# A change to a kernel

A Trainium2 kernel in raw Bass. Each change is traced through the code before it is run; then its result is given, and at the end why.

## The inputs

From the reference program:

~~~python
D_MODEL = 2048
BATCH = 1
SEQ = 512
DEPTH = 1
DEC_BATCH = 8
DEC_SEQ = 8
PAST_LEN = 512
PAGE_SIZE = 128
N_HEADS = 8
HEAD_DIM = 128
D_ATT = N_HEADS * HEAD_DIM
N_KV_HEADS = 2
GROUP = N_HEADS // N_KV_HEADS
IDX_HEADS = 16
IDX_DIM = 64
TOPK_MAX = 256
D_CONV = 1024
CONV_WIDTH = 31
N_META = 16
Q_BLOCK = 128
N_BRANCH = 2
DEEPNORM_ALPHA = (2.0 * DEPTH) ** 0.25
DEEPNORM_BETA = (8.0 * DEPTH) ** -0.25
LN_EPS = 1e-5
NEG = -1e30
IN_SPLITS = (D_ATT, N_KV_HEADS * HEAD_DIM, N_KV_HEADS * HEAD_DIM, IDX_HEADS * IDX_DIM, IDX_DIM,
             IDX_HEADS, D_ATT, 2 * D_CONV, D_CONV, N_BRANCH * D_MODEL)
D_IN = sum(IN_SPLITS)
kernel_name = 'dsa_conformer_gated_hybrid_step'
_drawn_inputs = setup_inputs
def setup_inputs(seed: int = 0) -> dict:
    key = jax.random.key(seed)
    ks = jax.random.split(key, 24)
    n_pages = PAST_LEN // PAGE_SIZE
    n_used = DEC_BATCH * n_pages
    n_phys = (n_used * 5 + 3) // 4
    f32 = jnp.float32
    nrm = lambda k, s: jax.random.normal(k, s, f32)
    page_table = jax.random.permutation(ks[6], n_phys)[:n_used].reshape(DEC_BATCH, n_pages).astype(jnp.int32)
    return {
        'x_prompt': nrm(ks[0], (BATCH, SEQ, D_MODEL)),
        'x_sample': nrm(ks[1], (DEC_BATCH, DEC_SEQ, D_MODEL)),
        'cache_k': nrm(ks[2], (n_phys, PAGE_SIZE, N_KV_HEADS, HEAD_DIM)),
        'cache_v': nrm(ks[3], (n_phys, PAGE_SIZE, N_KV_HEADS, HEAD_DIM)),
        'cache_idx_k': nrm(ks[4], (n_phys, PAGE_SIZE, IDX_DIM)),
        'state_conv': 0.5 * nrm(ks[5], (DEC_BATCH, CONV_WIDTH - 1, D_CONV)),
        'page_table': page_table,
        'meta_tokens': nrm(ks[7], (N_META, D_MODEL)),
        'w_in': nrm(ks[8], (D_MODEL, D_IN)) * D_MODEL ** -0.5,
        'ln_idx_g': 1.0 + 0.05 * nrm(ks[9], (IDX_DIM,)),
        'ln_idx_b': 0.02 * nrm(ks[10], (IDX_DIM,)),
        'w_dw': nrm(ks[11], (CONV_WIDTH, D_CONV)) * CONV_WIDTH ** -0.5,
        'b_dw': 0.02 * nrm(ks[12], (D_CONV,)),
        'ln_conv_g': 1.0 + 0.05 * nrm(ks[13], (D_CONV,)),
        'ln_conv_b': 0.02 * nrm(ks[14], (D_CONV,)),
        'w_att_out': nrm(ks[15], (D_ATT, D_MODEL)) * (D_ATT ** -0.5 * DEEPNORM_BETA),
        'w_conv_out': nrm(ks[16], (D_CONV, D_MODEL)) * (D_CONV ** -0.5 * DEEPNORM_BETA),
        'w_o': nrm(ks[17], (D_MODEL, D_MODEL)) * (D_MODEL ** -0.5 * DEEPNORM_BETA),
        'ln_post_g': 1.0 + 0.05 * nrm(ks[18], (D_MODEL,)),
        'ln_post_b': 0.02 * nrm(ks[19], (D_MODEL,)),
    }
def setup_inputs(seed=0):
    import zlib
    import numpy as np
    out = dict(_drawn_inputs(seed))
    spreads = {}
    factors = {'b_dw': 8.0, 'ln_conv_g': 8.0, 'ln_conv_b': 47.727, 'ln_post_b': 2.917, 'cache_k': 2.939}
    for name, (base, spread) in spreads.items():
        noise = np.random.default_rng([zlib.crc32(name.encode()), seed]).standard_normal(out[name].shape)
        drawn = base * np.exp(spread * noise) if base else spread * noise
        out[name] = __import__('jax').numpy.asarray(drawn.astype(out[name].dtype))
    for name, factor in factors.items():
        out[name] = (out[name] * factor).astype(out[name].dtype)
    return out
~~~

## The kernel

This version passes the check below. Parts that the changes do not touch are left out, as marked.

~~~python
from contextlib import ExitStack
import concourse.bass as bass
import numpy as np
from concourse import mybir
F32 = mybir.dt.float32
F32R = mybir.dt.float32r
I32 = mybir.dt.int32
ALU = mybir.AluOpType
ACT = mybir.ActivationFunctionType
AX_X = mybir.AxisListType.X
ds = bass.ds
P = 128
D = 2048
SEQ = 512
META = 16
LP = SEQ + META
DB = 8
DS = 8
PAST = 512
PAGES = PAST // P
HEADS, DH, KVH = 8, 128, 2
GROUP = HEADS // KVH
IH, IDIM = 16, 64
DC = 1024
CW = 31
TAIL = CW - 1
ALPHA = 2.0 ** 0.25
EPS = 1e-5
TOK = LP + DB * DS
HALF = TOK // 2
OUTT = slice(META, TOK)
OUTW = TOK - META
OUTH = OUTW // 2
YROWS = [P, P, P, P, OUTW - 4 * P]
IQ0 = P
IQW = TOK - IQ0
KC = D // P
TILES = 5
ROWS = [P, P, P, P, TOK - 4 * P]
LAST = LP - 4 * P
LS = PAST + DS
CUT = dict(q=0, kv=1024, iq=1536, ik=2560, za=2640, ga=3664, gb=4688, zc=5712, gt=6736)
MASKED = -3.0e38
TAKEN = -3.4e38
BETWEEN = -3.2e38
FAR = -1.0e32
PAD = 8
TOP_P = min(256, SEQ // 4)
TOP_S = min(256, LS // 4)
EXT = TAIL + LP
UW = EXT + DB * (TAIL + DS)
N_KV, N_IK, N_IQ, N_Q, N_GT, N_ZA, N_CU, N_Z2, N_G2, N_BR, N_WO = 0, 4, 5, 13, 21, 45, 47, 71, 77, 85, 101
# ... lines 53 to 56 left out
N_END = 117
C_OF = N_IQ
GT1 = N_ZA - N_GT
C_ID, C_TRI, C_DIV, C_SLOPE, C_PAD, C_NEW, C_DIV2, C_END = 0, 128, 256, 264, 267, 275, 291, 307
E_DIST, E_DIST4, E_REP, E_END = 0, LP, 2 * LP, 2 * LP + 3 * P
# ... lines 62 to 82 left out
        at = 4 * P + r if r < LAST else PAST + (r - LAST) % DS
        e[r, E_DIST4:E_DIST4 + LP] = k - at
    for half in range(2):
# ... lines 86 to 105 left out
LANDED = landed_after()
def build(nc, x_prompt, x_sample, cache_k, cache_v, cache_idx_k, state_conv, page_table,
# ... lines 108 to 114 left out
    def at(name, shape, dt, offset):
        return nc.alloc_sbuf_tensor_at(name, shape, dt, offset=base + offset)
    XB = KC * TOK * 4
# ... lines 118 to 124 left out
    BL = KC * P * 4
# ... lines 126 to 128 left out
    B0 = W0 + 6 * BL
    HB = 8 * TOK * 4
    xn = at("xn", [P, KC, TOK], F32, B0)
    qT = at("qT", [P, 8, TOK], F32, B0)
    iqT = at("iqT", [P, 8, TOK], F32, B0 + HB)
    zc = at("zc", [P, 8, TOK], F32, B0 + HB)
# ... lines 135 to 148 stand in the diff
    kv = at("kv", [P, TILES, 2 * KVH * DH], F32, R0 + 7104)
    v_new = at("v_new", [DS, DB // 2, KVH * DH], F32, R0 + 7104)
    scores_s = at("scores_s", [P, KVH, LP], F32, R0 + 13120)
    S0 = R0 + 17344
    bias_w = [P, 2 * P, 3 * P, 4 * P, PAD + LP]
    bias_at = [0, P, 3 * P, 6 * P, 10 * P]
    bias = at("bias", [P, sum(bias_w)], F32, S0)
    scores = at("scores", [P, 2, LP], F32, S0 + 7264)
    ikiw = at("ikiw", [P, TILES, IDIM + IH], F32, S0 + 11488)
    tmp_gate = at("tmp_gate", [P, 2, OUTW], F32, S0 + 7264)
# ... lines 159 to 164 stand in the diff
    q_new = at("q_new", [P, KVH, DB, GROUP * DS], F32, S0)
    pT_new = at("pT_new", [DS, 2, P], F32, R0 + 5248)
    U = at("U", [P, 8, UW], F32, R0)
    tmp_lin = at("tmp_lin", [P, 2, TOK], F32, R0 + 27584)
    tmp_tanh = at("tmp_tanh", [P, 2, TOK], F32, R0 + 27584 + 4736)
# ... lines 170 to 174 left out
    both_gates = at("both_gates", [P, KC, 2 * OUTW], F32, B0)
    gate0, gate1 = both_gates[:, :, 0:OUTW], both_gates[:, :, OUTW:]
    M0 = B0 + 2 * XB
    cst = at("cst", [P, C_END], F32, M0)
    ones = at("ones", [P, P], F32, M0 + 1248)
# ... lines 180 to 186 stand in the diff
    state = at("state", [P, 2, DC], F32, M0 + 3488)
    c_acc = at("c_acc", [P, TOK], F32, M0 + 3488)
    c_sum = at("c_sum", [P, TOK], F32, M0 + 3488 + 2368)
    c_rstd = at("c_rstd", [P, TOK], F32, M0 + 3488 + 4736)
    tailT = at("tailT", [P, 8, TAIL + DB * DS], F32, M0 + 3488 + 4736)
    yst = at("yst", [P, TILES, 24], F32, M0 + 3488 + 4736)
    m_tmp = at("m_tmp", [P, 2, OUTW], F32, M0 + 3488)
    ident = cst[:, C_ID:C_ID + P]
# ... lines 195 to 197 left out
    wcol = small[:, 48:56]
# ... lines 199 to 207 left out
    wcol_last = small[:, 125:127]
    with ExitStack() as ctx:
        ps_t = ctx.enter_context(nc.psum_tensor("ps", [P, 8 * 512], F32))
        ps = ps_t[:, :].rearrange("p (b n) -> p b n", b=8)
        def sem(name):
            return ctx.enter_context(nc.semaphore(name))
# ... lines 214 to 218 left out
        consts2_here = sem("consts2_here")
# ... lines 220 to 224 left out
        block_used = sem("block_used")
# ... lines 226 to 229 left out
        kv_ready = sem("kv_ready")
        ikiwT_ready = sem("ikiwT_ready")
        ikiw_out = sem("ikiw_out")
        ikiw_ready = sem("ikiw_ready")
        ik_var = sem("ik_var")
        ik_std = sem("ik_std")
        ik_ready = sem("ik_ready")
        tile_taken = sem("tile_taken")
        turned = sem("turned")
        turned_taken = sem("turned_taken")
# ... lines 240 to 246 stand in the diff
        sums_out = sem("sums_out")
        q_cleared = sem("q_cleared")
        last_scored = sem("last_scored")
        dw_out = sem("dw_out")
        dwT_ready = sem("dwT_ready")
        bias_ready = sem("bias_ready")
# ... lines 253 to 324 left out
        idx_stored = sem("idx_stored")
        iq_new_ready = sem("iq_new_ready")
# ... lines 327 to 336 left out
        O_NEW = [GROUPS + 4, GROUPS + 6]
        PAIRS = GT1 // 2
        assert PAIRS == O_NEW[1]
        HEAD_UNITS = 3 * IH
        STEPS = HEAD_UNITS // 2
# ... lines 342 to 349 stand in the diff
            return 2 if i < TILES - 1 else 4
        def units(s):
            i, h0, nh = groups[s]
            per = nh // 4
# ... lines 354 to 360 left out
        def _(sp):
# ... lines 362 to 370 left out
            def load_tile(n, c0, buf):
                buffer_free(n)
                sp.dma_start(raw[:, buf, :].rearrange("p (k c) -> p k c", k=KC),
                             w_cols(c0).rearrange("(k p) c -> p k c", p=P)).then_inc(raw_here[buf], 16)
            def load_tiles(n0, count, c0, c1=None):
                with sp.Fori(0, count // 2) as i:
                    if c1 is None:
                        load_tile(n0 + i * 2, c0 + i * 256, n0 % 2)
                        load_tile(n0 + 1 + i * 2, c0 + P + i * 256, (n0 + 1) % 2)
                    else:
                        load_tile(n0 + i * 2, c0 + i * P, n0 % 2)
                        load_tile(n0 + 1 + i * 2, c1 + i * P, (n0 + 1) % 2)
# ... lines 383 to 393 left out
            sp.dma_start(cst[:, :], consts).then_inc(consts_here, 16)
# ... lines 395 to 398 left out
            sp.dma_start(raw[:, 0, 0:KC * 80].rearrange("p (k c) -> p k c", k=KC),
                         w_cols(CUT["ik"], width=80).rearrange("(k p) c -> p k c", p=P)).then_inc(raw_here[0], 16)
# ... lines 401 to 408 left out
            def page(b, n):
                return sp.value_load(pages[0:1, b * PAGES + n:b * PAGES + n + 1], min_val=0,
                                     max_val=cache_k.shape[0] - 1)
            def load_idx(b):
                half = slice(64 * (b % 2), 64 * (b % 2) + 64)
# ... lines 414 to 422 stand in the diff
            sp.wait_ge(iw_stored, 16)
            for h in range(IH):
                p0 = 64 * (h % 2) + DS * (h // 2)
                sp.dma_start(wcol[p0:p0 + DS, :], iw_dram[LAST:ROWS[4], h:h + 1].rearrange("(b t) o -> t (b o)", t=DS),
                             allow_slow_non_contiguous=True).then_inc(wcol_here, 16)
            for j in range(IH // 2):
                sp.dma_start(wcol_last[LAST * j:LAST * (j + 1), :], iw_dram[0:LAST, 2 * j:2 * j + 2]
                             ).then_inc(wcol_here, 16)
            load_tile(N_Q, CUT["q"], N_Q % 2)
            sp.wait_ge(kv_ready, TILES)
            for t in range(4):
                for c, o in ((0, k_prompt), (1, v_prompt)):
                    sp.dma_start(o[0, t * P:(t + 1) * P].rearrange("t g d -> t (g d)"),
                                 kv[:, t, 256 * c:256 * c + 256]).then_inc(stored, 16)
                    stores[0] += 1
            for c, o, s in ((0, k_prompt, k_sample), (1, v_prompt, v_sample)):
                sp.dma_start(o[0, 4 * P:LP].rearrange("t g d -> t (g d)"),
                             kv[0:LAST, 4, 256 * c:256 * c + 256]).then_inc(stored, 16)
                sp.dma_start(s.rearrange("b t g d -> (b t) (g d)"),
                             kv[LAST:ROWS[4], 4, 256 * c:256 * c + 256]).then_inc(stored, 16)
                stores[0] += 2
            kv_stores = stores[0]
            sp.wait_ge(ik_ready, TILES)
            for t in range(4):
                sp.dma_start(idx_k_prompt[0, t * P:(t + 1) * P, :], ik_norm[:, t, 0, :]).then_inc(idx_stored, 16)
# ... lines 448 to 460 stand in the diff
                        v = page(4 * half + b, n)
                        sp.dma_start(vpage[:, b, n, :], cache_v[ds(v, 1)].rearrange("a t g d -> (a t) (g d)")
                                     ).then_inc(vpage_here, 16)
            def load_k(k, some=range(4)):
                half, g = divmod(k, KVH)
                for b4 in some:
                    for n in range(PAGES):
                        v = page(4 * half + b4, n)
                        sp.dma_start(kTs[:, b4, n * P:(n + 1) * P],
                                     cache_k[ds(v, 1), g].rearrange("a d t -> (a d) t")).then_inc(kTs_here, 16)
# ... lines 471 to 478 left out
            sp.wait_ge(bias_ready, TILES)
# ... lines 480 to 559 left out
        def _(pool):
            steps = [0]
            def link(ins):
                steps[0] += 1
                ins.then_inc(pool_step, 1)
                pool.wait_ge(pool_step, steps[0])
            def split_lo(n, buf, width=KC * P):
                pool.wait_ge(hi_ready, n + 1)
                nc.gpsimd.tensor_tensor(wlo[:, buf, 0:width], raw[:, buf, 0:width],
                                        whi[:, buf, 0:width].bitcast(F32), ALU.subtract).then_inc(lo_ready, 1)
# ... lines 570 to 576 left out
                                        ).then_inc(first_lo if k < 3 else lo_ready, 1)
            for n in range(1, N_IK):
                split_lo(n, n % 2)
            split_lo(N_IK, 0, KC * 80)
# ... lines 581 to 587 stand in the diff
                for b in range(2):
                    split_lo(N_Q + 2 + b + i * 2, (N_Q + b) % 2)
            split_lo(N_ZA, N_ZA % 2)
            def silu_za(n, j):
                pool.wait_ge(tile_taken, n - C_OF + 3)
# ... lines 593 to 597 left out
                nc.gpsimd.tensor_tensor(q, q, t, ALU.mult).then_inc(za_used, 1)
            def silu_zc(n, j):
                pool.wait_ge(tile_taken, n - C_OF + 3)
# ... lines 601 to 603 left out
                nc.gpsimd.tensor_tensor(lin, t, lin, ALU.add).then_inc(zc_done, 1)
# ... lines 605 to 632 left out
            src, dst = (N_END - 1) % 2, N_END % 2
# ... lines 634 to 639 left out
        def _(act):
            def split_hi(n, buf, landed, width=KC * P, first=False):
                act.wait_ge(raw_here[buf], landed)
                if not first:
                    act.wait_ge(block_used, n - 1)
                nc.scalar.activation(whi[:, buf, 0:width], raw[:, buf, 0:width], ACT.Copy).then_inc(hi_ready, 1)
            def tile_ps(b, width=OUTH):
                return ps[:, 2 * b:2 * b + 2, 0:width]
            def pairs(a):
                return a.rearrange("p (h t) -> p h t", h=2)
            def flat(a, j, cols=OUTT):
                return pairs(a[:, j, cols]) if isinstance(j, int) else \
                    a[:, ds(j, 1), cols].rearrange("p a (h t) -> p (a h) t", h=2)
            def each_pair(n0, count, take):
                with act.Fori(0, count // 2) as i:
                    for b in range(2):
                        n = n0 + b
                        split_hi(n + 1 + i * 2, (n + 1) % 2, LANDED[n + 1] + i * 16)
                        act.wait_ge(block_used, n + 1 + i * 2)
                        take(i, b)
            for k in range(KC):
                act.wait_ge(x_here[min(k, 3 + k // 4)], 16)
                nc.scalar.activation(xhi[:, k, :], xn[:, k, :], ACT.Copy).then_inc(xhi_ready, 1)
# ... lines 663 to 672 left out
            for t in range(TILES):
                if t < 4:
                    act.wait_ge(kv_out, t + 1)
                else:
                    act.wait_ge(block_used, N_IK)
                nc.scalar.activation(kv[0:ROWS[t], t, :], ps[0:ROWS[t], t, :], ACT.Copy).then_inc(kv_ready, 1)
            act.wait_ge(kv_ready, TILES)
            act.sem_inc(tile_taken, 2)
            split_hi(5, 1, LANDED[5])
            act.wait_ge(block_used, N_IK + 1)
            nc.scalar.activation(pairs(ikiwT[:, :]), ps[0:80, 5:7, 0:HALF], ACT.Copy).then_inc(ikiwT_ready, 1)
# ... lines 684 to 740 stand in the diff
                nc.scalar.activation(pairs(tmp_gate[:, b, :]), tile_ps(b), ACT.Tanh, scale=0.5).then_inc(tile_taken, 1)
                act.wait_ge(tile_taken, N_GT - C_OF + b + 3 + i * 2)
                act.dma_start(gates[i * 2 + b], tmp_gate[:, b, :]).then_inc(gate_stored[b], 16)
            def before_pair(s):
                if 1 <= s <= GROUPS:
# ... lines 746 to 748 left out
                    for k in range(4):
                        act.wait_ge(pT_out, 4 * (s - 1) + k + 1)
                        if nh == 8:
                            src, dst = [a.rearrange("p (u t) -> p u t", u=2)[:, :, 0:(i + 1) * P]
                                        for a in (ps[:, 4 + k, :], pT[:, k, :])]
                        else:
                            src, dst = [a[:, 0:(i + 1) * P] for a in (ps[:, 4 + k, :], pT[:, k, :])]
                        nc.scalar.activation(dst, src, ACT.Copy).then_inc(pT_ready, 1)
                if s == O_LAST:
                    act.wait_ge(last_pT_out, 1)
                    nc.scalar.activation(pT[:, 0, :], ps[:, 5, :], ACT.Copy)
                    nc.scalar.activation(pT[0:LAST, 1, 0:P], ps[0:LAST, 6, 0:P], ACT.Copy).then_inc(last_pT_ready, 1)
# ... lines 761 to 766 left out
            def exps(s):
                if s < GROUPS:
                    n = (groups[s][0] + 1) * P
                    for j, (h, count, k, off) in enumerate(units(s)):
                        act.wait_ge(max_ready, count + 1)
                        nc.scalar.activation(probs[:, k, off:off + n], probs[:, k, off:off + n], ACT.Exp,
                                             bias=neg_max[:, j:j + 1], accum_out=exp_sum[:, j:j + 1]
# ... lines 774 to 778 left out
                if s in (S_NEW[1], S_NEW[3]):
                    half = S_NEW.index(s) // 2
                    for g in range(KVH):
                        act.wait_ge(s_max, 2 * half + g + 1)
                        nc.scalar.activation(scores_s[:, g, 0:LS], scores_s[:, g, 0:LS], ACT.Exp,
                                             bias=neg_max[:, g:g + 1], accum_out=exp_sum[:, g:g + 1]).then_inc(s_exp, 1)
# ... lines 785 to 841 left out
            def normed(j):
# ... lines 843 to 846 left out
                nc.scalar.activation(tmp_lin[:, b, META:LP], U[:, j, TAIL + META:EXT], ACT.Identity,
                                     scale=half_g[:, j:j + 1], bias=half_b[:, j:j + 1])
                nc.scalar.activation(tmp_lin[:, b, LP:TOK].rearrange("p (b t) -> p b t", b=DB),
                                     sample_cols(U, j)[:, :, TAIL:], ACT.Identity,
                                     scale=half_g[:, j:j + 1], bias=half_b[:, j:j + 1]).then_inc(lin_ready, 1)
# ... lines 852 to 891 left out
            for r in range(16):
# ... lines 893 to 898 left out
                elif n + 1 < N_END:
                    src, dst = (n + 1) % 2, n % 2
# ... lines 901 to 907 left out
                for t in {1: (0, 1), 2: (2, 3), 3: (4,)}.get(r, ()):
                    rows = YROWS[t]
                    nc.scalar.mul(y[0:rows, t, :], y[0:rows, t, :], ALPHA).then_inc(y_scaled, 1)
            for i, t in enumerate(Y_ORDER):
                rows = YROWS[t]
# ... lines 913 to 915 left out
        def _(dve):
            steps = [0]
            def link(ins):
                steps[0] += 1
                ins.then_inc(dve_step, 1)
                dve.wait_ge(dve_step, steps[0])
# ... lines 922 to 927 left out
            dve.wait_ge(ikiw_ready, 2)
# ... lines 929 to 934 left out
            nc.vector.tensor_scalar(var, var, EPS, None, ALU.add).then_inc(ik_var, 1)
            dve.wait_ge(ik_std, 1)
            link(nc.vector.reciprocal(rs, rs))
            for t in range(TILES):
                r = ROWS[t]
                a = ik_norm[0:r, t, 0, :]
                link(nc.vector.tensor_scalar(a, ikiw[0:r, t, 0:IDIM], mv[0:r, 2 * t:2 * t + 1], rs[0:r, t:t + 1],
                                             ALU.subtract, ALU.mult))
                link(nc.vector.tensor_tensor(a, a, idx_gb[0:r, 0, :], ALU.mult))
                link(nc.vector.tensor_tensor(a, a, idx_gb[0:r, 1, :], ALU.add))
                nc.vector.tensor_copy(ik_norm[0:r, t, 1, :], a).then_inc(ik_ready, 1)
# ... lines 946 to 958 stand in the diff
            def gather(j):
                nc.vector.tensor_copy(iq_last[:, LAST * j:LAST * (j + 1)], iqT[:, j, 4 * P:LP])
                for par in range(2):
                    new = iqT[64 * par:64 * par + 64, j, LP:TOK].rearrange("p (b o t) -> p o b t", o=2, t=DS)
                    for odd in range(2):
# ... lines 964 to 972 stand in the diff
                    nc.vector.tensor_scalar(sc(i), src, w, None, ALU.mult).then_inc(relu_used, 1)
# ... lines 974 to 991 stand in the diff
                    nc.vector.max(top8[0:rows, :], sc(i)).then_inc(topk_step, 1)
                    dve.wait_ge(topk_step, done + 1 + r * 2)
                    nc.vector.memset(wait_carrier, 0.0)
# ... lines 995 to 1011 stand in the diff
            nc.vector.tensor_copy(q_last[:, :].rearrange("p (h t) -> p h t", h=HEADS), qT[:, :, 4 * P:LP]
                                  ).then_inc(q_last_ready, 1)
            for s in range(GROUPS + 1):
                if s >= 1:
# ... lines 1016 to 1245 left out
        def _(pe):
            mm = nc.tensor.matmul
# ... lines 1248 to 1287 left out
            def one_tile(n0, b, i=0, **cols):
                n = n0 + b
                block_ready(n + i * 2)
                pe.wait_ge(tile_taken, n - C_OF + 1 + i * 2)
                if isinstance(n0, int) and N_CU <= n < N_G2 and kind_at(n)[0] in ("ga", "gb"):
                    cols = dict(t0=0, width=HALF)
                tile_block(n % 2, 2 * b, **cols).then_inc(block_used, 1)
            def tile_pair(n0, i, **cols):
                for b in range(2):
                    one_tile(n0, b, i, **cols)
            def tiles(n0, count, **cols):
                turns = count // 4
                if turns:
                    with pe.Fori(0, turns) as i:
                        tile_pair(n0, i * 2, **cols)
                        tile_pair(n0 + 2, i * 2, **cols)
                if count % 4:
                    tile_pair(n0 + 4 * turns, 0, **cols)
            for n in range(2):
# ... lines 1307 to 1318 left out
                ins.then_inc(block_used, 1)
# ... lines 1320 to 1324 left out
            for k in range(KC):
                for m, (b, x) in enumerate(((0, xhi), (0, xlo), (1, xhi))):
                    for half in range(2):
                        ins = mm(ps[0:80, 5 + half, 0:HALF], w[b][:, k, :], x[:, k, half * HALF:(half + 1) * HALF],
                                 start=(k == 0 and m == 0), stop=(k == KC - 1 and m == 2))
            ins.then_inc(block_used, 1)
            pe.wait_ge(consts_here, 16)
            pe.wait_ge(dw_here, 16 * 6)
            for j in range(8):
# ... lines 1334 to 1405 stand in the diff
                    mm(ps[32 * b4:32 * b4 + 32, 4 + g, :], q_new[:, g, 4 * half + b4, :], kTs[:, b4, :],
                       start=True, stop=True)
                for b4 in range(4):
                    b = 4 * half + b4
                    mm(ps[32 * b4:32 * b4 + 32, 6, DS * g:DS * g + DS], q_new[:, g, b, :],
                       kT[:, g, LP + DS * b:LP + DS * b + DS], start=True, stop=True).then_inc(s_logits, 1)
            def before_pair(s):
# ... lines 1413 to 1421 left out
                if s == O_LAST:
# ... lines 1423 to 1425 left out
                    nc.tensor.transpose(ps[0:LAST, 6, 0:P], probs_last[:, 4 * P:LP], ident).then_inc(last_pT_out, 1)
# ... lines 1427 to 1433 left out
            def within_pair(s):
# ... lines 1435 to 1452 left out
                if s == S_LAST:
                    pe.wait_ge(q_last_ready, 1)
                    pe.wait_ge(o_taken, GROUPS)
                    for g in range(KVH):
                        rows = slice(64 * g, 64 * g + 64)
# ... lines 1458 to 1460 left out
                    s4 = bias[0:r, bias_at[4] + PAD:bias_at[4] + PAD + LP]
# ... lines 1462 to 1474 left out
                if s in O_NEW:
# ... lines 1476 to 1479 left out
                    for g in range(KVH):
# ... lines 1481 to 1485 left out
                        for b4 in range(4):
                            rows = slice(32 * b4, 32 * b4 + 32)
                            ins = mm(ps[rows, 7, out], pT_new[:, g, rows], v_new[:, b4, v], start=False, stop=True)
                    ins.then_inc(s_o_out, 1)
                if s in S_NEW:
# ... lines 1491 to 1498 left out
                    if k % 2 == 0:
                        r = ROWS[4]
                        s4 = bias[0:r, bias_at[4] + PAD:bias_at[4] + PAD + LS]
# ... lines 1502 to 1616 left out
~~~

## The check

Each version is built for the chip and then run in the instruction-level simulator with its race detector on. The run must end, and the outputs must be finite and agree with the reference within bounds. A version can fail by a data race, a semaphore race, a deadlock, NaN or inf, wrong values, a read of memory that it has not written, or a refusal by the build. The simulator fills memory that was never written with NaN and refuses most reads of bytes that still belong to an earlier tile.

## Change 1, to the kernel above

~~~diff
--- before.py
+++ after.py
@@ -135,14 +135,12 @@
     vpage = at("vpage", [P, 4, PAGES, 2 * DH], F32, B0 + HB)
     dist_c = at("dist_c", [P, 2 * LP], F32, B0 + HB)
     rep_c = at("rep_c", [P, 3 * P], F32, B0 + HB + 16384)
-    idx_kT = at("idx_kT", [P, DB // 2, PAST], F32, B0)
-    w_sel = at("w_sel", [P, DB, ROWS[4]], F32, B0 + 8192)
-    ik_norm = at("ik_norm", [P, TILES, 2, IDIM], F32, B0 + 10752)
+    idx_kT = at("idx_kT", [P, DB // 2, PAST], F32, B0 + HB + 4224)
+    relus = at("relus", [P, 8, 4 * P], F32, B0)
     dw_rows = at("dw_rows", [CW + 3, DC], F32, B0 + 13312)
     idx_gb = at("idx_gb", [P, 2, IDIM], F32, B0 + 17408)
     R0 = B0 + 2 * HB
     kT = at("kT", [P, KVH, TOK], F32, R0)
-    ikT2 = at("ikT2", [P, LP], F32, B0 + 13312)
     ik_new = at("ik_new", [P, DB * DS], F32, R0 + 4736)
     iq_last = at("iq_last", [P, IH // 2 * LAST], F32, R0 + 5248)
     w_last = at("w_last", [P, 2, ROWS[4]], F32, R0 + 5760)
@@ -159,6 +157,8 @@
     pT = at("pT", [P, GROUP, 4 * P], F32, S0 + 12000)
     bias_s = at("bias_s", [P, LP], F32, S0 + 2048)
     ikiwT = at("ikiwT", [IDIM + IH, TOK], F32, S0 + 17184)
+    ikT2 = at("ikT2", [P, LP], F32, S0 + 15136)
+    w_sel = at("w_sel", [P, DB, ROWS[4]], F32, S0 + 17248)
     o_rows = at("o_rows", [P, KVH * DH], F32, R0 + 13120)
     q_last = at("q_last", [P, HEADS * LAST], F32, R0 + 4736)
     iq_new = at("iq_new", [P, DB // 2, 2, IH // 2 * DS], F32, S0 + 13088)
@@ -180,7 +180,8 @@
     dwT = at("dwT", [P, 8, CW + 3], F32, M0 + 1760)
     small = at("small", [P, 128], F32, M0 + 2848)
     pages = at("pages", [1, DB * PAGES], I32, M0 + 3360)
-    relus = at("relus", [P, 4, 4 * P], F32, M0 + 3488)
+    ik_norm = at("ik_norm", [P, TILES, 2, IDIM], F32, M0 + 3488)
+    few = at("few", [P, 2 * LAST + DB * DS], F32, M0 + 3488 + 4096)
     probs = at("probs", [P, GROUP, 4 * P], F32, M0 + 3488)
     probs_last = at("probs_last", [P, LP], F32, M0 + 3488)
     kTs = at("kTs", [P, DB // 2, PAST], F32, M0 + 3488)
@@ -240,7 +241,11 @@
         iw_stored = sem("iw_stored")
         wcol_here = sem("wcol_here")
         wsel_ready = sem("wsel_ready")
-        idx_here = [sem(f"idx_here{i}") for i in range(4)]
+        idx_here = [sem(f"idx_here{i}") for i in range(DB // 2)]
+        few_out = sem("few_out")
+        few_ready = sem("few_ready")
+        prod_out = sem("prod_out")
+        prod_ready = sem("prod_ready")
         idx_out = sem("idx_out")
         relu_ready = sem("relu_ready")
         relu_used = sem("relu_used")
@@ -342,8 +347,17 @@
         even = [(2 * (k // 3), 1 + k % 3) for k in range(STEPS)]
         odd = [(h + 1, i) for h, i in even]
         head_units = even[:1] + [u for k in range(1, STEPS) for u in (even[k], odd[k - 1])] + odd[-1:]
-        def idx_bank(v):
-            return (2048, 3072, 1024)[v % 3]
+        UNITS_BY = [0, 8, 16, 23, 29, 35, 41, HEAD_UNITS]
+        assert all(head_units[u][0] // 2 <= g + 1 for g in range(6) for u in range(UNITS_BY[g], UNITS_BY[g + 1]))
+        unit_bank = [(4, 5, 6, 7, 1, 3)[u % 6] for u in range(HEAD_UNITS)]
+        unit_bank[HEAD_UNITS - 2] = 2
+        unit_after = [max([k + 1 for k in range(u) if unit_bank[k] == unit_bank[u]], default=0)
+                      for u in range(HEAD_UNITS)]
+        PRODS = 2 + DB
+        PROD_PAIRS = PRODS // 2
+        def few_cols(v):
+            return slice(LAST * v, LAST * v + LAST) if v < 2 else \
+                slice(2 * LAST + DS * (v - 2), 2 * LAST + DS * (v - 1))
         Y_BANK = 4
         Y_ORDER = (0, 1, 2, 4, 3)
         def y_parts(i):
@@ -414,9 +428,7 @@
                 for n in range(PAGES):
                     v = page(b, n)
                     sp.dma_start(idx_kT[half, b // 2, n * P:(n + 1) * P],
-                                 cache_idx_k[ds(v, 1), :, :].rearrange("a d t -> (a d) t")).then_inc(idx_here[b % 4], 16)
-            for b in range(4):
-                load_idx(b)
+                                 cache_idx_k[ds(v, 1), :, :].rearrange("a d t -> (a d) t")).then_inc(idx_here[b // 2], 16)
             load_tiles(N_IQ, 8, CUT["iq"])
             sp.wait_ge(ikiw_ready, 2)
             sp.dma_start(iw_dram[:, :], ikiw[0:ROWS[4], 4, IDIM:]).then_inc(iw_stored, 16)
@@ -448,13 +460,19 @@
             sp.dma_start(idx_k_prompt[0, 4 * P:LP, :], ik_norm[0:LAST, 4, 0, :]).then_inc(idx_stored, 16)
             sp.dma_start(idx_k_sample.rearrange("b t d -> (b t) d"), ik_norm[LAST:ROWS[4], 4, 0, :]
                          ).then_inc(idx_stored, 16)
-            for b in range(4, DB):
-                load_idx(b)
-            load_tile(N_Q + 1, CUT["q"] + P, (N_Q + 1) % 2)
-            sp.wait_ge(idx_out, HEAD_UNITS + 2 + DB)
-            sp.dma_start(dist_c[:, :], consts2[:, 0:2 * LP]).then_inc(consts2_here, 16)
-            sp.dma_start(rep_c[:, :], consts2[:, E_REP:E_END]).then_inc(consts2_here, 16)
-            load_tiles(N_Q + 2, 6, CUT["q"] + 2 * P)
+            for q in (1, 2):
+                load_tile(N_Q + q, CUT["q"] + q * P, (N_Q + q) % 2)
+            sp.wait_ge(idx_out, HEAD_UNITS)
+            sp.wait_ge(iq_new_ready, IH // 2)
+            for p in range(DB // 2):
+                load_idx(2 * p)
+                load_idx(2 * p + 1)
+                if p == 0:
+                    sp.dma_start(dist_c[:, :], consts2[:, 0:2 * LP]).then_inc(consts2_here, 16)
+                    sp.dma_start(rep_c[:, :], consts2[:, E_REP:E_END]).then_inc(consts2_here, 16)
+                q = p + 3
+                load_tile(N_Q + q, CUT["q"] + q * P, (N_Q + q) % 2)
+            load_tile(N_Q + 7, CUT["q"] + 7 * P, (N_Q + 7) % 2)
             def load_v(half, some=range(4)):
                 for b in some:
                     for n in range(PAGES):
@@ -581,7 +599,7 @@
             with pool.Fori(0, (N_Q + 2 - N_IQ) // 2) as i:
                 for b in range(2):
                     split_lo(N_IQ + b + i * 2, (N_IQ + b) % 2)
-            pool.wait_ge(idx_stored, 16 * 6)
+            pool.wait_ge(relu_used, HEAD_UNITS)
             pool.wait_ge(hi_ready, N_Q + 3)
             nc.gpsimd.memset(qT[:, :, 0:META], 0.0).then_inc(q_cleared, 1)
             with pool.Fori(0, (N_ZA - N_Q - 2) // 2) as i:
@@ -684,57 +702,73 @@
             act.wait_ge(dw_out, 1)
             nc.scalar.activation(dwT[:, :, :], ps[:, 7, 0:8 * (CW + 3)].rearrange("p (j r) -> p j r", j=8), ACT.Copy
                                  ).then_inc(dwT_ready, 1)
-            def take_iq(first):
-                def take(i, b):
-                    j = i * 2 + b + first
-                    dst = iqT[:, j, IQ0:TOK] if isinstance(j, int) else \
-                        iqT[:, ds(j, 1), IQ0:TOK].rearrange("p a t -> p (a t)")
-                    nc.scalar.activation(dst, ps[:, 2 * b, 0:IQW], ACT.Copy).then_inc(tile_taken, 1)
-                return take
-            each_pair(N_IQ, 2, take_iq(0))
+            scale = (IDIM ** -0.5) * (IH ** -0.5)
+            def take_iq(j):
+                act.wait_ge(block_used, N_IQ + j + 1)
+                nc.scalar.activation(iqT[:, j, IQ0:TOK], ps[:, 2 * (j % 2), 0:IQW], ACT.Copy).then_inc(tile_taken, 1)
+            def take_units(u0, u1):
+                for u in range(u0, u1):
+                    n = (head_units[u][1] + 1) * P
+                    act.wait_ge(idx_out, u + 1)
+                    if u >= 8:
+                        act.wait_ge(relu_used, u - 7)
+                    nc.scalar.activation(relus[:, u % 8, 0:n], ps[:, unit_bank[u], 0:n], ACT.Relu, scale=scale
+                                         ).then_inc(relu_ready, 1)
+            def next_hi(n):
+                split_hi(n + 1, (n + 1) % 2, LANDED[n + 1])
+            next_hi(N_IQ)
+            take_iq(0)
             act.wait_ge(ikiw_out, 1)
             nc.scalar.activation(ikiw[:, 0:4, :], ps[:, 5, 0:320].rearrange("p (t c) -> p t c", t=4), ACT.Copy
                                  ).then_inc(ikiw_ready, 1)
             nc.scalar.activation(ikiw[0:ROWS[4], 4, :], ps[0:ROWS[4], 5, 320:400], ACT.Copy).then_inc(ikiw_ready, 1)
-            each_pair(N_IQ + 2, 2, take_iq(2))
+            next_hi(N_IQ + 1)
             act.wait_ge(ik_var, 1)
             nc.scalar.activation(rs, mv.rearrange("p (t c) -> p t c", c=2)[:, :, 1], ACT.Sqrt).then_inc(ik_std, 1)
-            each_pair(N_IQ + 4, 4, take_iq(4))
+            take_iq(1)
+            next_hi(N_IQ + 2)
             act.wait_ge(turned, 1)
-            nc.scalar.activation(kT[:, :, 0:512], ps[:, 4:6, :], ACT.Copy).then_inc(turned_taken, 1)
+            nc.scalar.activation(ikT2[:, 0:512], ps[:, 7, :], ACT.Copy).then_inc(turned_taken, 1)
             act.wait_ge(turned, 2)
-            nc.scalar.activation(kT[:, :, 512:TOK], ps[:, 6, 0:160].rearrange("p (g t) -> p g t", g=2), ACT.Copy
-                                 ).then_inc(turned_taken, 1)
-            act.wait_ge(turned, 3)
-            nc.scalar.activation(ikT2[:, 0:512], ps[:, 7, :], ACT.Copy).then_inc(turned_taken, 1)
-            act.wait_ge(turned, 4)
-            nc.scalar.activation(ikT2[:, 512:LP], ps[:, 2, 0:LAST], ACT.Copy)
-            nc.scalar.activation(ik_new[:, :], ps[:, 2, LAST:80], ACT.Copy).then_inc(turned_taken, 1)
-            scale = (IDIM ** -0.5) * (IH ** -0.5)
-            for u, (h, i) in enumerate(head_units):
-                n = (i + 1) * P
-                act.wait_ge(idx_out, u + 1)
-                if u >= 4:
-                    act.wait_ge(relu_used, u - 3)
-                nc.scalar.activation(relus[:, u % 4, 0:n], ps[:, 4 + u % 4, 0:n], ACT.Relu, scale=scale
-                                     ).then_inc(relu_ready, 1)
-            act.wait_ge(relu_used, HEAD_UNITS)
-            for v in range(2 + DB):
-                n, o = (LP if v < 2 else LS), idx_bank(v)
-                act.wait_ge(idx_out, HEAD_UNITS + v + 1)
-                if v >= 2:
-                    act.wait_ge(sums_out, v - 1)
-                nc.scalar.activation(scores[:, v % 2, 0:n], ps_t[:, o:o + n], ACT.Relu, scale=scale
-                                     ).then_inc(relu_ready, 1)
-            act.wait_ge(sums_out, 2 + DB)
-            nc.scalar.activation(bias[0:ROWS[4], bias_at[4] + PAD:], ps_t[0:ROWS[4], 0:LP], ACT.Copy
-                                 ).then_inc(last_scored, 1)
-            def take_q(i, b):
-                nc.scalar.activation(flat(qT, i * 2 + b), tile_ps(b), ACT.Copy, scale=DH ** -0.5
-                                     ).then_inc(tile_taken, 1)
-            act.wait_ge(idx_stored, 16 * 6)
-            each_pair(N_Q, 8, take_q)
-            act.wait_ge(relu_used, HEAD_UNITS)
+            nc.scalar.activation(ikT2[:, 512:LP], ps[:, 4, 0:LAST], ACT.Copy)
+            nc.scalar.activation(ik_new[:, :], ps[:, 4, LAST:80], ACT.Copy).then_inc(turned_taken, 1)
+            take_iq(2)
+            for g in range(5):
+                take_units(UNITS_BY[g], UNITS_BY[g] + 2)
+                next_hi(N_IQ + 3 + g)
+                take_units(UNITS_BY[g] + 2, UNITS_BY[g + 1])
+                take_iq(3 + g)
+            take_units(UNITS_BY[5], HEAD_UNITS)
+            for q in range(8):
+                n = N_Q + q
+                next_hi(n)
+                if q == 0:
+                    act.wait_ge(relu_used, HEAD_UNITS)
+                    act.wait_ge(idx_stored, 16 * 6)
+                if q == 1:
+                    act.wait_ge(few_out, 1)
+                    nc.scalar.activation(few[:, :], ps[:, 7, 0:2 * LAST + DB * DS], ACT.Relu, scale=scale
+                                         ).then_inc(few_ready, 1)
+                if 1 <= q <= PROD_PAIRS:
+                    for v in (2 * q - 2, 2 * q - 1):
+                        act.wait_ge(prod_out, v + 1)
+                        if v >= 2:
+                            act.wait_ge(sums_out, v - 1)
+                        nc.scalar.activation(scores[:, v % 2, 0:512], ps[:, 4 + v % 2, :], ACT.Relu, scale=scale
+                                             ).then_inc(prod_ready, 1)
+                if q == PROD_PAIRS + 1:
+                    act.wait_ge(sums_out, PRODS)
+                    s4 = bias[0:ROWS[4], bias_at[4] + PAD:]
+                    nc.scalar.activation(s4[:, 0:512], ps[0:ROWS[4], 6, :], ACT.Copy).then_inc(last_scored, 1)
+                    nc.scalar.activation(s4[:, 512:], ps[0:ROWS[4], 7, P:P + LAST], ACT.Copy).then_inc(last_scored, 1)
+                if q == 7:
+                    act.wait_ge(turned, 3)
+                    nc.scalar.activation(kT[:, :, 0:512], ps[:, 4:6, :], ACT.Copy).then_inc(turned_taken, 1)
+                    act.wait_ge(turned, 4)
+                    nc.scalar.activation(kT[:, :, 512:TOK], ps[:, 6, 0:160].rearrange("p (g t) -> p g t", g=2), ACT.Copy
+                                         ).then_inc(turned_taken, 1)
+                act.wait_ge(block_used, n + 1)
+                nc.scalar.activation(flat(qT, q), tile_ps(q % 2), ACT.Copy, scale=DH ** -0.5).then_inc(tile_taken, 1)
             def take_gate(i, b):
                 if i:
                     act.wait_ge(gate_stored[b], i * 16)
@@ -946,13 +980,6 @@
             dve.wait_ge(dw_out, 1)
             link(nc.vector.memset(w_sel[:, :, :], 0.0))
             link(nc.vector.memset(w_last[:, :, :], 0.0))
-            dve.wait_ge(wcol_here, 16 * (IH + IH // 2))
-            for b in range(DB):
-                nc.vector.tensor_scalar(w_sel[:, b, LAST + DS * b:LAST + DS * b + DS], cst[:, C_DIV:C_DIV + DS],
-                                        wcol[:, b:b + 1], None, ALU.mult).then_inc(wsel_ready, 1)
-            for par in range(2):
-                nc.vector.tensor_scalar(w_last[:, par, 0:LAST], cst[:, C_DIV2:C_DIV2 + LAST],
-                                        wcol_last[:, par:par + 1], None, ALU.mult).then_inc(wsel_ready, 1)
             def sc(i):
                 rows = P if i < 4 else ROWS[4]
                 return bias[0:rows, bias_at[i]:bias_at[i] + bias_w[i]]
@@ -964,9 +991,8 @@
                         ins = nc.vector.tensor_copy(iq_new[64 * odd:64 * odd + 64, :, par, DS * j:DS * j + DS],
                                                     new[:, odd, :, :])
                 ins.then_inc(iq_new_ready, 1)
-            dve.wait_ge(tile_taken, 8 + 2)
             for u, (h, i) in enumerate(head_units):
-                src = relus[:, u % 4, 0:(i + 1) * P]
+                src = relus[:, u % 8, 0:(i + 1) * P]
                 w = ikiw[:, i, IDIM + h:IDIM + h + 1]
                 dve.wait_ge(relu_ready, u + 1)
                 if h == 0:
@@ -974,18 +1000,38 @@
                 else:
                     dve.wait_ge(relu_used, head_units.index((h - 1, i)) + 1)
                     nc.vector.scalar_tensor_tensor(sc(i), src, w, sc(i), ALU.mult, ALU.add).then_inc(relu_used, 1)
-                if i == 3 and 4 <= h < 4 + IH // 2:
-                    gather(h - 4)
+                if i == 3 and h % 2:
+                    gather(h // 2)
+            dve.wait_ge(wcol_here, 16 * (IH + IH // 2))
+            for b in range(DB):
+                nc.vector.tensor_scalar(w_sel[:, b, LAST + DS * b:LAST + DS * b + DS], cst[:, C_DIV:C_DIV + DS],
+                                        wcol[:, b:b + 1], None, ALU.mult).then_inc(wsel_ready, 1)
+            for par in range(2):
+                nc.vector.tensor_scalar(w_last[:, par, 0:LAST], cst[:, C_DIV2:C_DIV2 + LAST],
+                                        wcol_last[:, par:par + 1], None, ALU.mult).then_inc(wsel_ready, 1)
             dve.wait_ge(relu_used, HEAD_UNITS)
             for i in range(1, 4):
                 link(nc.vector.tensor_tensor(sc(i)[:, i * P:(i + 1) * P], sc(i)[:, i * P:(i + 1) * P],
                                              cst[:, C_TRI:C_TRI + P], ALU.add))
             link(nc.vector.tensor_copy(sc(4)[:, 0:PAD], cst[0:ROWS[4], C_PAD:C_PAD + PAD]))
+            def bias_of(i):
+                rows = P if i < 4 else ROWS[4]
+                s = sc(i) if i < 4 else sc(4)[:, PAD:]
+                n = bias_w[i] if i < 4 else LP
+                link(nc.vector.tensor_scalar(s, s, BETWEEN, FAR, ALU.is_ge, ALU.mult))
+                dist = dist_c[0:rows, 0:n] if i < 4 else dist_c[0:rows, LP:LP + n]
+                nc.vector.scalar_tensor_tensor(s, dist, float(-i * P) if i < 4 else 0.0, s, ALU.add, ALU.add
+                                               ).then_inc(bias_ready, 1)
             done = 0
             for i, rounds in ((1, TOP_P // 8), (2, TOP_P // 8), (3, TOP_P // 8), (4, (TOP_S + 6) // 8)):
                 rows = P if i < 4 else ROWS[4]
                 if i == 4:
-                    dve.wait_ge(last_scored, 1)
+                    dve.wait_ge(consts2_here, 32)
+                    for k in range(1, 4):
+                        bias_of(k)
+                    link(nc.vector.tensor_scalar(sc(0), cst[:, C_TRI:C_TRI + P], 1e-6, None, ALU.mult))
+                    nc.vector.tensor_tensor(sc(0), sc(0), dist_c[:, 0:P], ALU.add).then_inc(bias_ready, 1)
+                    dve.wait_ge(last_scored, 2)
                     link(nc.vector.tensor_tensor(sc(4)[:, PAD + 4 * P:], sc(4)[:, PAD + 4 * P:],
                                                  cst[0:ROWS[4], C_NEW:C_NEW + META], ALU.add))
                 with dve.Fori(0, rounds) as r:
@@ -995,17 +1041,7 @@
                     nc.vector.match_replace(sc(i), top8[0:rows, :], sc(i), TAKEN).then_inc(topk_step, 1)
                     dve.wait_ge(topk_step, done + 2 + r * 2)
                 done += 2 * rounds
-            dve.wait_ge(consts2_here, 32)
-            for i in range(1, 5):
-                rows = P if i < 4 else ROWS[4]
-                s = sc(i) if i < 4 else sc(4)[:, PAD:]
-                n = bias_w[i] if i < 4 else LP
-                link(nc.vector.tensor_scalar(s, s, BETWEEN, FAR, ALU.is_ge, ALU.mult))
-                dist = dist_c[0:rows, 0:n] if i < 4 else dist_c[0:rows, LP:LP + n]
-                nc.vector.scalar_tensor_tensor(s, dist, float(-i * P) if i < 4 else 0.0, s, ALU.add, ALU.add
-                                               ).then_inc(bias_ready, 1)
-            link(nc.vector.tensor_scalar(sc(0), cst[:, C_TRI:C_TRI + P], 1e-6, None, ALU.mult))
-            nc.vector.tensor_tensor(sc(0), sc(0), dist_c[:, 0:P], ALU.add).then_inc(bias_ready, 1)
+            bias_of(4)
             dve.wait_ge(bias_ready, TILES)
             dve.wait_ge(tile_taken, N_GT - C_OF + 2)
             dve.wait_ge(dwT_ready, 1)
@@ -1334,72 +1370,98 @@
                 ins = nc.tensor.transpose(ps[:, 7, j * (CW + 3):(j + 1) * (CW + 3)], dw_rows[:, j * P:(j + 1) * P],
                                           cst[0:CW + 3, C_ID:C_ID + CW + 3])
             ins.then_inc(dw_out, 1)
-            tile_pair(N_IQ, 0, t0=IQ0, width=IQW)
+            one_tile(N_IQ, 0, t0=IQ0, width=IQW)
             pe.wait_ge(ikiwT_ready, 1)
             for t in range(TILES):
                 ins = nc.tensor.transpose(ps[0:ROWS[t], 5, 80 * t:80 * t + 80], ikiwT[:, t * P:t * P + ROWS[t]],
                                           cst[0:80, C_ID:C_ID + 80])
             ins.then_inc(ikiw_out, 1)
-            tiles(N_IQ + 2, 6, t0=IQ0, width=IQW)
-            pe.wait_ge(tile_taken, 8 + 2)
-            pe.wait_ge(kv_ready, TILES)
-            pe.wait_ge(ikiw_ready, 2)
-            for g in range(2):
-                for t in range(4):
-                    ins = nc.tensor.transpose(ps[:, 4 + g, t * P:t * P + P], kv[:, t, g * P:g * P + P], ident)
-            ins.then_inc(turned, 1)
-            r = ROWS[4]
-            for g in range(2):
-                ins = nc.tensor.transpose(ps[:, 6, 80 * g:80 * g + 80], kv[0:r, 4, g * P:g * P + P],
-                                          cst[0:r, C_ID:C_ID + r])
-            ins.then_inc(turned, 1)
+            one_tile(N_IQ, 1, t0=IQ0, width=IQW)
+            pe.wait_ge(dwT_ready, 1)
             pe.wait_ge(ik_ready, TILES)
             for t in range(4):
                 ins = nc.tensor.transpose(ps[:, 7, t * P:t * P + P],
                                           ik_norm[:, t, :, :].rearrange("p c d -> p (c d)"), ident)
             ins.then_inc(turned, 1)
-            nc.tensor.transpose(ps[:, 2, 0:80], ik_norm[0:r, 4, :, :].rearrange("p c d -> p (c d)"),
+            r = ROWS[4]
+            nc.tensor.transpose(ps[:, 4, 0:80], ik_norm[0:r, 4, :, :].rearrange("p c d -> p (c d)"),
                                 cst[0:r, C_ID:C_ID + r]).then_inc(turned, 1)
-            pe.wait_ge(turned_taken, 4)
-            for u, (h, i) in enumerate(head_units):
-                n = (i + 1) * P
-                half = slice(64 * (h % 2), 64 * (h % 2) + 64)
-                if u >= 4:
-                    pe.wait_ge(relu_ready, u - 3)
-                mm(ps[:, 4 + u % 4, 0:n], iqT[half, h // 2, i * P:(i + 1) * P], ikT2[half, 0:n], start=True, stop=True
-                   ).then_inc(idx_out, 1)
-            def idx_products(v):
-                o = idx_bank(v)
-                pe.wait_ge(relu_ready, HEAD_UNITS if v < 3 else HEAD_UNITS + v - 2)
+            def idx_units(u0, u1):
+                for u in range(u0, u1):
+                    h, i = head_units[u]
+                    n = (i + 1) * P
+                    half = slice(64 * (h % 2), 64 * (h % 2) + 64)
+                    pe.wait_ge(tile_taken, h // 2 + 1 + 2)
+                    if unit_after[u]:
+                        pe.wait_ge(relu_ready, unit_after[u])
+                    mm(ps[:, unit_bank[u], 0:n], iqT[half, h // 2, i * P:(i + 1) * P], ikT2[half, 0:n],
+                       start=True, stop=True).then_inc(idx_out, 1)
+            one_tile(N_IQ + 2, 0, t0=IQ0, width=IQW)
+            pe.wait_ge(turned_taken, 2)
+            for g in range(5):
+                idx_units(UNITS_BY[g], UNITS_BY[g + 1])
+                one_tile(N_IQ + 2 + (g + 1) // 2 * 2, (g + 1) % 2, t0=IQ0, width=IQW)
+            idx_units(UNITS_BY[5], HEAD_UNITS)
+            def idx_operands(v):
                 if v < 2:
                     half = slice(64 * v, 64 * v + 64)
-                    mm(ps_t[:, o:o + 512], iq_last[half, :], ikT2[half, 0:512], start=True, stop=True)
-                    ins = mm(ps_t[:, o + 512:o + LP], iq_last[half, :], ikT2[half, 512:LP], start=True, stop=True)
-                else:
-                    b = v - 2
-                    half = slice(64 * (b % 2), 64 * (b % 2) + 64)
-                    pe.wait_ge(idx_here[b % 4], 16 * PAGES * (b // 4 + 1))
-                    lhs = iq_new[half, b // 2, :, :].rearrange("p c t -> p (c t)")
-                    mm(ps_t[:, o:o + PAST], lhs, idx_kT[half, b // 2, :], start=True, stop=True)
-                    ins = mm(ps_t[:, o + PAST:o + LS], lhs, ik_new[half, DS * b:DS * b + DS], start=True, stop=True)
-                ins.then_inc(idx_out, 1)
-            pe.wait_ge(wsel_ready, DB + 2)
-            pe.wait_ge(iq_new_ready, IH // 2)
-            idx_products(0)
-            idx_products(1)
-            for v in range(2 + DB):
-                if v % 2 == 0 and v + 2 < 2 + DB:
-                    idx_products(v + 2)
-                    idx_products(v + 3)
-                pe.wait_ge(relu_ready, HEAD_UNITS + v + 1)
-                w = w_last[:, v, :] if v < 2 else w_sel[:, v - 2, :]
-                n = LP if v < 2 else LS
-                mm(ps[0:ROWS[4], 0, :], w, scores[:, v % 2, 0:512], start=(v == 0), stop=(v == 1 + DB))
-                mm(ps[0:ROWS[4], 1, 0:n - 512], w, scores[:, v % 2, 512:n], start=(v == 0), stop=(v == 1 + DB)
-                   ).then_inc(sums_out, 1)
-            pe.wait_ge(last_scored, 1)
-            tiles(N_Q, 8)
+                    return iq_last[half, :], ikT2[half, 0:512], ikT2[half, 512:LP]
+                b = v - 2
+                half = slice(64 * (b % 2), 64 * (b % 2) + 64)
+                return (iq_new[half, b // 2, :, :].rearrange("p c t -> p (c t)"), idx_kT[half, b // 2, :],
+                        ik_new[half, DS * b:DS * b + DS])
+            def idx_products(p):
+                if p:
+                    pe.wait_ge(idx_here[p - 1], 16 * PAGES * 2)
+                    pe.wait_ge(prod_ready, 2 * p)
+                for v in (2 * p, 2 * p + 1):
+                    queries, keys, _ = idx_operands(v)
+                    mm(ps[:, 4 + v % 2, :], queries, keys, start=True, stop=True).then_inc(prod_out, 1)
+            def idx_select(v):
+                return w_last[:, v, :] if v < 2 else w_sel[:, v - 2, :]
+            def idx_sums(p):
+                pe.wait_ge(prod_ready, 2 * p + 2)
+                for v in (2 * p, 2 * p + 1):
+                    mm(ps[0:ROWS[4], 6, :], idx_select(v), scores[:, v % 2, 0:512], start=(v == 0),
+                       stop=(v == PRODS - 1)).then_inc(sums_out, 1)
+            def turn_keys():
+                pe.wait_ge(kv_ready, TILES)
+                pe.wait_ge(last_scored, 2)
+                for g in range(2):
+                    for t in range(4):
+                        ins = nc.tensor.transpose(ps[:, 4 + g, t * P:t * P + P], kv[:, t, g * P:g * P + P], ident)
+                ins.then_inc(turned, 1)
+                for g in range(2):
+                    ins = nc.tensor.transpose(ps[:, 6, 80 * g:80 * g + 80], kv[0:r, 4, g * P:g * P + P],
+                                              cst[0:r, C_ID:C_ID + r])
+                ins.then_inc(turned, 1)
+            for q in range(8):
+                if q == 1:
+                    pe.wait_ge(iq_new_ready, IH // 2)
+                    pe.wait_ge(relu_ready, HEAD_UNITS)
+                    for v in range(PRODS):
+                        queries, _, newest = idx_operands(v)
+                        ins = mm(ps[:, 7, few_cols(v)], queries, newest, start=True, stop=True)
+                    ins.then_inc(few_out, 1)
+                if q >= 2 and q - 2 < PROD_PAIRS:
+                    if q == 2:
+                        pe.wait_ge(wsel_ready, DB + 2)
+                    idx_sums(q - 2)
+                if q >= 1 and q - 1 < PROD_PAIRS:
+                    idx_products(q - 1)
+                if q == 2:
+                    pe.wait_ge(few_ready, 1)
+                    for v in range(PRODS):
+                        n = LAST if v < 2 else DS
+                        mm(ps[0:ROWS[4], 7, P:P + n], idx_select(v), few[:, few_cols(v)], start=(v == 0),
+                           stop=(v == PRODS - 1))
+                if q == 7:
+                    turn_keys()
+                if q == 0:
+                    pe.wait_ge(relu_ready, max(u + 1 for u in range(HEAD_UNITS) if unit_bank[u] == 1))
+                one_tile(N_Q + q - q % 2, q % 2)
             pe.wait_ge(q_cleared, 1)
+            pe.wait_ge(turned_taken, 4)
             def logits_new(k):
                 half, g = divmod(k, KVH)
                 for b4 in range(4):
~~~

### Trace

1. Hunks in order.
- Buffers: `idx_kT` moves to B0+HB+4224. `relus` becomes [P,8,512] at B0. `ikT2` moves to S0+15136, `w_sel` to S0+17248, `ik_norm` to M0+3488. `few` is new at M0+3488+4096.
- Semaphores: `few_out`, `few_ready`, `prod_out`, `prod_ready` are added; `idx_here` now counts per batch pair.
- `UNITS_BY`, `unit_bank` (4,5,6,7,1,3, with unit 46 on bank 2), `unit_after`, `few_cols`.
- SP: `load_idx` moves behind `idx_out`≥48 and `iq_new_ready`≥8, interleaved with q tile loads.
- Pool: the `qT` memset waits on `relu_used`≥48.
- ACT: iq takes interleave with relus; the q loop carries few, products, `last_scored` and the `kT` copies.
- DVE: `w_sel` fill moves later, `gather(h//2)` on odd h, `bias_of` reordered.
- PE: units interleave with iq tiles; products, sums and `turn_keys` sit in the q loop.

2. Byte ranges. HB = 8·592·4 = 18944.
- `relus` is 16384 bytes, B0..B0+16384. It overlaps `qT`, and `dw_rows` (13312..17408) in slots 6 (12288..14336) and 7. It stops short of `idx_gb` at 17408.
- `idx_kT` is 8192 bytes, HB+4224..12416, between `dist_c` (0..4224) and `rep_c` (16384). All three lie over `iqT`.
- `ikT2` is 2112 bytes, S0+15136..17248, so 64 bytes overlap `ikiwT` (17184..19552).
- `w_sel` is 2560 bytes, S0+17248..19808, over `ikiwT`.
- `iq_new` (13088..15136) ends where `ikT2` begins.
- `ik_norm` takes 2560 bytes; `few` starts at 4096 and is 384 bytes long, so the two are apart.

3. `relus` over `dw_rows`. The PE reads `dw_rows` and increments `dw_out`. ACT passes `act.wait_ge(dw_out, 1)` before any relu, which orders the pair. Against `qT`, Pool and ACT both wait `relu_used`≥48 before writing.

4. `ikT2` tail over `ikiwT`. The PE transposes of `ikiwT` end in `ikiw_out`. ACT waits `ikiw_out`≥1 before writing `ikT2[:, 512:LP]`. Ordered.

5. `w_sel` over `ikiwT`. DVE's memset follows `dve.wait_ge(ikiw_ready, 2)`. `ikiw_ready` comes from ACT copies issued after `ikiw_out`, so the PE reads are complete. The memset is linked before the later fill.

6. PSUM banks of the units. Iq tiles use `ps[:, 2*(j%2), 0:IQW]` with IQW = 464, so banks 0 and 2.
- Unit 0 (bank 4) and unit 3 (bank 7): `pe.wait_ge(turned_taken, 2)` covers ACT's reads of banks 4 and 7.
- The transpose into bank 4 follows ACT's kv read: ACT waits `kv_ready`≥5, later increments `ikiwT_ready`, and the PE waits on that.
- Bank 5: ACT's `ikiw` copies lead to `ikiw_ready`, `ik_ready`, then the PE wait. Bank 6: `ikiwT_ready`.
- Banks 1 and 3: kv copies, covered as bank 4 is.
- Unit 46 (bank 2, `unit_after` 0): the last user is iq tile 7 (b=1, bank 2). `even[23]`=(14,3) is unit 45, `odd[22]`=(15,2) is unit 46. Its wait is `tile_taken`≥10, which is `take_iq(7)`. Closed.
- q=0 writes banks 0,1: the last bank-1 unit is 40 (46 was reassigned), wait `relu_ready`≥41. q=1 writes banks 2,3 after `relu_ready`≥48.

7. Does a unit need an iq tile not yet taken? Group 0, units 0..7: (0,1),(0,2),(1,1),(0,3),(1,2),(2,1),(1,3),(2,2); tiles 0 and 1. The assert for g=1: units 8..15 reach `even[8]`=(4,3), tile 2 ≤ 2. g=2: unit 22 is `odd[10]`=(7,2), unit 21 `even[11]`=(6,3), tile 3. g=3: unit 27 is `even[14]`=(8,3), tile 4. g=4: unit 33 is (10,3), tile 5. g=5: unit 39 is (12,3), tile 6. The assert holds. PE group g needs tile g+1; ACT has taken tile g+2 before `take_units` of group g. Units 41..47 need tile 7, taken at the end of g=4. No cycle here.

8. Weight chain in the group loop. PE tile 3+g needs `split_hi(N_IQ+3+g)`, which is `next_hi(N_IQ+2+g)`: for g=0 issued before the loop, otherwise in group g−1. `next_hi(N_IQ+3+g)` splits tile N_IQ+4+g and waits `block_used`≥N_IQ+3+g, meaning iq tile 2+g is done, which precedes PE group g. At g=4 the tile is N_Q, whose load sits behind `ikiw_ready` and `iw_stored` on SP, both early. `buffer_free` and `LANDED` are left out.

9. `gather(j)` lost `dve.wait_ge(tile_taken, 10)`. It runs after unit (2j+1,3), whose `relu_ready` follows a matmul that waited `tile_taken`≥j+3. Tile j has been written. h=1,3,…,15 give eight gathers, matching `iq_new_ready`≥8. `iq_last` at R0+5248 and `iq_new` at S0+13088 were written after the same kind of chain before. SP overwrites `iqT` only after `idx_out`≥48 and `iq_new_ready`≥8; the increment sits on the last copy of the gather, and the Trainium skill (PSUM page) calls the VectorE queue strict FIFO.

10. The q loop. PE q=1: few matmuls into bank 7 columns 0..96, products 0,1 into banks 4,5, all after `relu_ready`≥48. ACT q=1 takes few, then products. PE q=2: sums(0) waits `prod_ready`≥2, products(1) waits `idx_here[0]`≥128 (eight DMAs, own semaphore). The few sums wait `few_ready` before rewriting bank 7 at 128..144; v=0 with `start` covers 16 columns, later ones accumulate on 16 or 8, as in the old bank-1 form. ACT q=2 waits `sums_out`≥v−1 = 1, 2 before reusing `scores`. PE q=6 runs sums(4); ACT q=6 waits `sums_out`≥10, which also covers the earlier bank-7 matmuls since matmuls complete in order. PE q=7 waits `last_scored`≥2 before `turn_keys`.

11. SP against the q loop. Tiles N_Q+1, N_Q+2 load before the `idx_out` wait. Tile N_Q+2 reuses the buffer of N_Q, freed by its split or by PE q=0, neither of which needs later SP work. ACT's `next_hi(N_Q+q)` at the head of trip q needs tile q+1 loaded, its buffer freed by tile q−1. PE products(p+1) at q=p+2 needs `load_idx` of p, issued before tile p+3 and after tile p+2. Acyclic. Pool waits `relu_used`≥48, then `hi_ready`≥N_Q+3 from ACT q=1, then `split_lo(N_Q+2)` for PE q=2. No cycle.

12. `ik_norm` and `few` at M0+3488. `ik_norm` is read by SP stores (`idx_stored`) and PE transposes. ACT waits `idx_stored`≥96 at q=0, before `probs` or `kTs` can follow. Earlier users of these bytes are not in the printed lines. `few` is read by PE before `sums_out` reaches 10.

13. `scores` (S0+7264..11488) is written at 0:512 only and read at 0:512. `kv` survives until `turn_keys`: `v_new` and `scores_s` overlay it, and their first writers are left out; they sit near `bias_ready`≥5, which now follows `last_scored`≥2 through `bias_of(4)` but not `turned`. `load_k`/`load_v` and any `v_new` load come after `load_tile(N_Q+7)` on SP; the waits at lines 471–478 are not printed. `vpage` over `idx_kT` has the same unseen guard; `bias_ready`≥5 implies all products finished.

14. `bias_ready` still totals 5, with tile 4 last. `relu_ready` now ends at 48. `turned_taken`≥4 guards `kT` before logits.

15. Weighing. No printed line gives a fault; every new overlay traced has a closing wait. The riskiest new access is unit 46 in bank 2, closed by `pe.wait_ge(tile_taken, h // 2 + 1 + 2)`, and the late read of `kv` in `turn_keys`, whose first overwriters are unseen. A race there is the possible failure; the forecast is a pass.

Verdict before the run: it passes the check (chance of passing: 62 in 100).

### Result

The version failed with a data race.

~~~text
PsumBankConflict: PSUM bank conflict (core 0): PE WRITE(ps) and the earlier PE WRITE(ps) both use PSUM bank 7, partitions 0-31, and nothing orders them: the earlier instruction is PE instruction #883 and engine PE is only synchronized with PE instructions through #786. PSUM collision: two Tensor Engine matmuls from different row tiles (stationary operands at SBUF partitions 0 and 64, tiling mode 64x128) write the same PSUM bank quadrant (partitions 0-127 and 0-127) without ordering. The PE array runs different row tiles of one tiling mode concurrently; on trn2 this is NRT error 1004 (PSUM_COLLISION) at 4 or more fp32 columns per matmul and silently wrong sums at 1-2 columns.
Prior Instruction I-7491 :  PE Matmult wait:S[relu_ready]>=48 out=[dt.float32@ps_set+3584:[[4096, 128], [1, 16]]] in=[dt.float32@ikT2_83_set+512:[[528, 64], [1, 16]], dt.float32@iq_last_71_set:[[128, 64], [1, 128]]] start_tensor_calc=True stop_tensor_calc=True tile_size=(64, 128) tile_position=(0, 0) 
Current Instruction I-7492 :  PE Matmult out=[dt.float32@ps_set+3600:[[4096, 128], [1, 16]]] in=[dt.float32@ikT2_83_set+34304:[[528, 64], [1, 16]], dt.float32@iq_last_71_set+8192:[[128, 64], [1, 128]]] start_tensor_calc=True stop_tensor_calc=True tile_size=(64, 128) tile_position=(64, 0) 
~~~

## Trying a fix

The message names two PE matmuls into bank 7. Instruction I-7491 writes 16 fp32 columns from byte 3584 of `ps` with operands at partition 0. I-7492 writes the next 16 from 3600 with operands at partition 64, and PE is synchronized only through #786 while the earlier write is #883.

They are v=0 and v=1 of the new loop `mm(ps[:, 7, few_cols(v)], queries, newest, ...)`. `idx_operands` alternates row tiles with v, so all ten neighbours clash in pairs, and disjoint columns do not help. Step 10 of the trace counted only the wait in front of the loop.

A repair can separate the row tiles by bank or by a wait. At q=1 bank 6 is idle: its units are past `relu_ready`≥48 and sums begin at q=2. Even v goes to bank 6, odd v to bank 7. `few` becomes two 48-column halves, and `few_ready` must precede the first sum, which reuses bank 6. `idx_products` already splits its halves over banks 4 and 5.

~~~diff
--- before.py
+++ after.py
@@ -182,5 +182,5 @@
     pages = at("pages", [1, DB * PAGES], I32, M0 + 3360)
     ik_norm = at("ik_norm", [P, TILES, 2, IDIM], F32, M0 + 3488)
-    few = at("few", [P, 2 * LAST + DB * DS], F32, M0 + 3488 + 4096)
+    few = at("few", [P, 2, LAST + DB // 2 * DS], F32, M0 + 3488 + 4096)
     probs = at("probs", [P, GROUP, 4 * P], F32, M0 + 3488)
     probs_last = at("probs_last", [P, LP], F32, M0 + 3488)
@@ -357,6 +357,6 @@
         PROD_PAIRS = PRODS // 2
         def few_cols(v):
-            return slice(LAST * v, LAST * v + LAST) if v < 2 else \
-                slice(2 * LAST + DS * (v - 2), 2 * LAST + DS * (v - 1))
+            c0 = 0 if v < 2 else LAST + DS * (v // 2 - 1)
+            return slice(c0, c0 + (LAST if v < 2 else DS))
         Y_BANK = 4
         Y_ORDER = (0, 1, 2, 4, 3)
@@ -748,5 +748,5 @@
                 if q == 1:
                     act.wait_ge(few_out, 1)
-                    nc.scalar.activation(few[:, :], ps[:, 7, 0:2 * LAST + DB * DS], ACT.Relu, scale=scale
+                    nc.scalar.activation(few[:, :, :], ps[:, 6:8, 0:LAST + DB // 2 * DS], ACT.Relu, scale=scale
                                          ).then_inc(few_ready, 1)
                 if 1 <= q <= PROD_PAIRS:
@@ -1442,17 +1442,17 @@
                     for v in range(PRODS):
                         queries, _, newest = idx_operands(v)
-                        ins = mm(ps[:, 7, few_cols(v)], queries, newest, start=True, stop=True)
+                        ins = mm(ps[:, 6 + v % 2, few_cols(v)], queries, newest, start=True, stop=True)
                     ins.then_inc(few_out, 1)
                 if q >= 2 and q - 2 < PROD_PAIRS:
                     if q == 2:
                         pe.wait_ge(wsel_ready, DB + 2)
+                        pe.wait_ge(few_ready, 1)
                     idx_sums(q - 2)
                 if q >= 1 and q - 1 < PROD_PAIRS:
                     idx_products(q - 1)
                 if q == 2:
-                    pe.wait_ge(few_ready, 1)
                     for v in range(PRODS):
                         n = LAST if v < 2 else DS
-                        mm(ps[0:ROWS[4], 7, P:P + n], idx_select(v), few[:, few_cols(v)], start=(v == 0),
+                        mm(ps[0:ROWS[4], 7, P:P + n], idx_select(v), few[:, v % 2, few_cols(v)], start=(v == 0),
                            stop=(v == PRODS - 1))
                 if q == 7:
~~~

Each bank now receives the small products of one row tile only, and both banks are free after `relu_ready`≥48. The halves hold 16 + 4·8 = 48 columns each, so `few` stays 384 bytes. ACT reads banks 6 and 7 before `few_ready`, which now guards both sums. The earlier wait closes no cycle, since ACT takes `few` at q=1. The remaining risk is a second fault at left-out users of the moved buffers. Chance of passing: 77 in 100.

The patched version passed the check.

The run confirms that separating the row tiles by bank removes the fault, and the patch cures it; the patched version was not run on a chip. All of the change stays. The first sum now also waits on `few_ready`, though `prod_ready` already followed that read in ACT's program order. No run tested this moved wait alone. One correction: "byte 3584 of `ps`" is an element offset, 7·512 in fp32 elements.

## Why change 1 failed

The rule is in the message and in the Trainium skill, "PSUM — Partial Sum Buffer": different row tiles cannot access one bank at the same time, and software must order them. Both give error 1004 at 4 or more fp32 columns, and these matmuls write 16 or 8, so a chip would likely be harmed too (not run).

Before the change, `idx_bank(v)` sent consecutive v to separate bank pairs, and reuse waited on `relu_ready`.

The trace in hindsight. Step 10 passed over the fault: "few matmuls into bank 7 columns 0..96, products 0,1 into banks 4,5, all after `relu_ready`≥48". It ordered these writes against earlier work only and did not ask whether they are ordered among themselves. It never evaluated `half` in `idx_operands`, which alternates with v while the bank stays 7. Step 15's "No printed line gives a fault" was therefore false.

The trace named no second fault, and the patched version showed none.

To carry over. When a change packs several matmul outputs into one PSUM bank, work out the start partition of each matmul's operands. Matmuls of one tiling mode from different row tiles (here 0 and 64) whose outputs share a 32-partition quadrant need separate banks, or a semaphore wait or an explicit drain between them, even at disjoint columns.
